# A change to a kernel

A Trainium2 kernel in raw Bass. Each change is traced through the code before it is run; then its result is given, and at the end why.

## The inputs

From the reference program:

~~~python
D_MODEL = 1024
BATCH = 1
SEQ = 256
DEPTH = 1
A_HEADS = 4
A_HEAD_DIM = 128
IDX_HEADS = 8
IDX_DIM = 64
TOPK_MAX = 256
B_HEADS = 4
B_KEY_DIM = 128
B_VAL_DIM = 128
B_CHUNK = 64
C_HEADS = 4
C_Q_RANK = 384
C_KV_RANK = 256
C_NOPE = 128
C_ROPE = 64
C_V = 128
ROPE_THETA = 10000.0
REL_BUCKETS = 32
REL_MAX_DIST = 128
D_FF = -(-8 * D_MODEL // (3 * 256)) * 256
QBLOCK = 128
EPS = 1e-6
N_BRANCH = 3
NEG_BIG = -1e30
LB_FLOOR = 1e-30
A_WIDTH = A_HEADS * A_HEAD_DIM
B_WIDTH = B_HEADS * B_VAL_DIM
C_WIDTH = C_HEADS * C_V
IN_SPLITS = (A_HEADS * A_HEAD_DIM, A_HEAD_DIM, A_HEAD_DIM,
             IDX_HEADS * IDX_DIM, IDX_DIM, IDX_HEADS,
             B_HEADS * B_KEY_DIM, B_HEADS * B_KEY_DIM,
             B_HEADS * B_VAL_DIM, B_HEADS * B_VAL_DIM,
             C_Q_RANK, C_KV_RANK, C_ROPE,
             N_BRANCH * D_MODEL)
IN_COLS = sum(IN_SPLITS)
PLE_DIM = 256
HEAD_DIM = 64
FOX_HEADS = 8
SB_HEADS = 8
FOX_WIDTH = FOX_HEADS * HEAD_DIM
D_FF_2 = 2816
def setup_inputs(seed=0):
    out = dict(first_inputs(seed))
    for name, value in second_inputs(seed + 1).items():
        if name != "x":
            out[name + "_2"] = value
    return out
def setup_inputs(seed=0):
    import zlib
    import numpy as np
    out = dict(_drawn_inputs(seed))
    spreads = {}
    factors = {'mla_q_norm': 8.0,
     'mla_kv_norm': 8.0,
     'hgrn_out_norm': 8.0,
     'attn_norm': 3.34,
     'ffn_norm': 5.05,
     'final_norm': 2.706,
     'ffn1_norm_2': 2.786,
     'forget_bias_2': 45.888,
     'q_norm_2': 8.0,
     'k_norm_2': 8.0,
     'ffn2_norm_2': 3.329,
     'ple_norm_2': 54.144}
    for name, (base, spread) in spreads.items():
        noise = np.random.default_rng([zlib.crc32(name.encode()), seed]).standard_normal(out[name].shape)
        drawn = base * np.exp(spread * noise) if base else spread * noise
        out[name] = __import__('jax').numpy.asarray(drawn.astype(out[name].dtype))
    for name, factor in factors.items():
        out[name] = (out[name] * factor).astype(out[name].dtype)
    return out
~~~

## The kernel

This version passes the check below. Parts that the changes do not touch are left out, as marked.

~~~python
from contextlib import ExitStack
import numpy as np
import concourse.bass as bass
from concourse import mybir
F32 = mybir.dt.float32
F32R = mybir.dt.float32r
I32 = mybir.dt.int32
ACT = mybir.ActivationFunctionType
ALU = mybir.AluOpType
AX = mybir.AxisListType
P = 128
T = 256
# ... lines 13 to 36 left out
N_CONST = C_SEL + P * FOX_H
# ... lines 38 to 85 left out
def stream_plan():
# ... lines 87 to 95 left out
    add("w_bi", 2, full, full // 2)
# ... lines 97 to 118 left out
TILES, FIRST = stream_plan()
BLOCKS, ENDS = {}, {}
def plan_blocks():
    n = 0
    g = FIRST
    plan = [("kpe_ik", 2, lambda i: 0), ("iq", 4, lambda i: 1 + i // 2), ("avw", 2, lambda i: 3),
            ("projT_b", 14, lambda i: 4 + i // 2), ("bq", 4, lambda i: g["w_projT_c"] + i // 2),
            ("bi", 2, lambda i: g["w_bi"] + 1), ("bg", 4, lambda i: g["w_projT_d"] + i // 2),
            ("gates1a", 8, lambda i: g["w_gates1a"] + i // 2),
            ("q_c", 6, lambda i: g["w_qb"] + i // 3), ("kv_c", 6, lambda i: g["w_kvb"]),
            ("gates1b", 16, lambda i: g["w_gates1b"] + i // 2), ("up1", 24, lambda i: g["w_up1"] + i // 4),
# ... lines 130 to 132 left out
            ("fvl", 4, lambda i: g["w_fvl"] + 1), ("qk2", 16, lambda i: g["w_qk2"] + i // 2),
            ("sv", 2, lambda i: g["w_sv"] + 1), ("gates2", 16, lambda i: g["w_gates2"] + i // 2),
# ... lines 135 to 138 left out
        BLOCKS[name] = n
# ... lines 140 to 146 left out
def order_of_work():
    o, tile = [], [0]
    def tiles(n):
        for _ in range(n):
# ... lines 151 to 210 left out
    tiles(1); steps("sb_x01", "fox_p10", "fox_o0", "sb_t01", "sb_s10")
    tiles(1); steps("fox_t10", "sb_o0", "fox_s11", "sb_m10")
    tiles(1); steps("sb_x10", "fox_p11", "sb_t10", "sb_s11")
    tiles(1); steps("fox_t11", "sb_m11")
# ... lines 215 to 239 left out
def build(nc, a, out_t):
    with ExitStack() as ctx:
        sems = {}
        def S(name):
            if name not in sems:
                sems[name] = ctx.enter_context(nc.semaphore(name))
            return sems[name]
# ... lines 247 to 258 left out
        con = fixed("con", (N_CONST,))
# ... lines 260 to 272 left out
        ident = con[:, C_ID:C_ID + P]
        ones = con[:, C_ONE:C_ONE + P]
        ones64 = con[:, C_ONE64:C_ONE64 + P]
        swap = con[:, C_SWAP:C_SWAP + P]
# ... lines 277 to 357 left out
        gates2 = arena("gates2", 6144, (16, T))
# ... lines 359 to 384 left out
        acc = [ctx.enter_context(nc.psum_tensor(f"acc{i}", [P, 512], F32)) for i in range(4)]
# ... lines 386 to 396 left out
        def causal(tt, c0):
            return con[:, c0 + (P if tt == 0 else 0):c0 + T]
# ... lines 399 to 413 left out
        LATE_BLOCK = {b + k: (s, k) for s, (_, b) in RESIDUAL_OF.items() for k in range(KD)}
# ... lines 415 to 417 left out
        TOKEN_MAJOR = {BLOCKS[b] + k for b, ks in (("avw", (0, 1)), ("bi", (0, 1)), ("kv_c", (4, 5)),
                                                   ("fvl", (0, 1, 2, 3)), ("sv", (0, 1))) for k in ks}
# ... lines 420 to 422 left out
        def _(sp):
            e = EARLY_CONST
            sp.dma_start(con[:, 0:e], a["consts"][:, 0:e]).then_inc(S("con_loaded"), 16)
# ... lines 426 to 435 left out
                    .then_inc(S("pos_loaded"), 16)
            sp.dma_start(relb[R_DIF:R_DIF + BUCKETS, :], a["rel_bias"].rearrange("(b h) -> b h", h=A_H))\
                .then_inc(S("rel_loaded"), 16)
            sp.dma_start(raw[:, 1, 0:TILES[1][2]], a["w_projT_a"][1]).then_inc(S("w_loaded1"), 16)
            sp.dma_start(con[:, e:], a["consts"][:, e:]).then_inc(S("masks_loaded"), 16)
            def load(src, slot, n, lo_needed):
                sp.wait_ge(S("w_lo"), lo_needed)
                sp.dma_start(raw[:, slot, 0:n], src).then_inc(S(f"w_loaded{slot}"), 16)
            def load_run(name, count):
                g0 = FIRST[name]
                n = TILES[g0][2]
                with sp.Fori(0, count // 2) as i:
                    for j in range(2):
                        load(a[name][i * 2 + j], j, n, i * 4 + 2 * (g0 + j) - 2)
            def place_bias(tt):
                sp.wait_ge(S("bias_staged"), tt + 1)
                ks, c0 = P * (tt + 1), P * tt
                for m in range(4):
                    sp.dma_start(bias[m::4, :, c0:c0 + ks], stage[tt][:, ks * m:ks * m + ks])\
                        .then_inc(S("bias_placed"), 16)
            done = set()
            for g, (name, i, n, _) in enumerate(TILES):
                if name[2:4] in ("gu", "dn"):
                    if name not in done:
                        done.add(name)
                        load_run(name, KF if "gu" in name else 16)
                    if name == "w_gu0" and i == KF - 1:
                        sp.wait_ge(S("block_freed"), BLOCKS["gu0"] + 1)
                        sp.dma_start(fb[:], a["forget_bias"].partition_broadcast(P)).then_inc(S("fb_loaded"), 16)
                    if name == "w_gu2" and i == KF - 1:
                        sp.wait_ge(S("block_freed"), BLOCKS["gu2"] + 1)
                        sp.dma_start(praw[:], a["pT"].rearrange("k p t -> p k t")).then_inc(S("p_loaded"), 16)
                    continue
                if g >= 2:
                    load(a[name][i], g % 2, n, 2 * g - 2)
                if g in (7, 11):
                    place_bias(0 if g == 7 else 1)
            for k in range(KD):
                sp.wait_ge(S("out_ready"), k + 1)
                sp.dma_start(out_t[k], x[:, k, :]).then_inc(S("stored"), 16)
            sp.wait_ge(S("stored"), 16 * KD)
        @block.tensor
        def _(pe):
            def mm(out, w, m, start, stop):
                return nc.tensor.matmul(out, w, m, start=start, stop=stop, skip_group_check=True)
            def one_region(bank, hi, lo, h, first, last):
                mm(bank[:, 0:T], hi, h[:, 0:T], first, False)
                mm(bank[:, 0:T], hi, h[:, T:2 * T], False, False)
                return mm(bank[:, 0:T], lo, h[:, 0:T], False, last)
            def block_t(slot, c0, n_k, n, h, k0=0, first=True, last=True):
                for k in range(n_k):
                    c = c0 + k * P
                    m = one_region(acc[n % 4], whi[:, slot, c:c + P], wlo[:, slot, c:c + P], h[:, k0 + k, :],
                                   first and k == 0, last and k == n_k - 1)
                return m
            def block_n(slot, c0, pitch, width, n_k, n, h, tt, k0=0, first=True, last=True):
                out = acc[n % 4][:, 0:width]
                for k in range(n_k):
                    c = c0 + k * pitch
                    hi_t = h[:, k0 + k, P * tt:P * tt + P]
                    lo_t = h[:, k0 + k, T + P * tt:T + P * tt + P]
                    mm(out, hi_t, whi[:, slot, c:c + width], first and k == 0, False)
                    mm(out, hi_t, wlo[:, slot, c:c + width], False, False)
                    m = mm(out, lo_t, whi[:, slot, c:c + width], False, last and k == n_k - 1)
                return m
            def half_ready(g, half):
                pe.wait_ge(S("w_lo"), 2 * g + half + 1)
            def first_tile(g, n):
                bank_free(n + 1)
                half_ready(g, 1)
                mixed = g in MS_BEFORE
                src = (ms1 if TILES[g][0] == "w_out1" else ms2) if mixed else hs
                for k in range(KD):
                    if mixed:
                        pe.wait_ge(S("ms_lo"), MS_BEFORE[g] + k + 1)
                    else:
                        pe.wait_ge(S("hs_lo"), HS_BEFORE[g] + k + 1)
                    for b in range(2):
                        c = (b * KD + k) * P
                        m = one_region(acc[(n + b) % 4], whi[:, g % 2, c:c + P], wlo[:, g % 2, c:c + P],
# ... lines 516 to 521 stand in the diff
                pe.wait_ge(S("squares_added"), (KD - 2) * (i + 1))
                mm(t[:, 0, :], ones, sq_sum[:], True, False)
                pe.wait_ge(S("square"), KD * (i + 1))
                m = mm(t[:, 0, :], ones, sq_ring[:, (KD - 1) % 2, :], False, True)
                if name == "norm2":
                    pe.wait_ge(S("squares2_added"), KD - 2)
                    mm(t[:, 1, :], ones, sq_sum2[:], True, False)
                    pe.wait_ge(S("square2"), KD)
                    m = mm(t[:, 1, :], ones, sq_ring2[:, (KD - 1) % 2, :], False, True)
                m.then_inc(S("t_full"), 1)
            def bank_free(n):
                if n >= 4:
                    pe.wait_ge(S("block_freed"), n - 3)
            def mixer_split(name, branch):
                if (name, branch) == ("w_up1", 1):
                    pe.wait_ge(S("hgrn_split"), 1)
                else:
                    last = {"w_up1": ("dsa_o", None, "mla_o"), "w_up2": ("fox_o1", "sb_o1")}[name][branch]
                    pe.wait_ge(S("a_freed"), TURN_A[last] + 1)
            def tile(g):
                name, i, _, _ = TILES[g]
                slot = g % 2
                first_of = {"w_projT_a": (BLOCKS["kpe_ik"], 2), "w_projT_b": (BLOCKS["projT_b"], 2),
                            "w_projT_c": (BLOCKS["bq"], 2), "w_projT_d": (BLOCKS["bg"], 2),
                            "w_gates1a": (BLOCKS["gates1a"], 2),
                            "w_gates1b": (BLOCKS["gates1b"], 2), "w_out1": (BLOCKS["out1"], 2),
                            "w_qk2": (BLOCKS["qk2"], 2), "w_gates2": (BLOCKS["gates2"], 2),
                            "w_out2": (BLOCKS["out2"], 2), "w_pg": (BLOCKS["pgp"], 2)}
                if (g in HS_BEFORE or g in MS_BEFORE) and name != "w_fvl":
                    first_tile(g, first_of[name][0])
                    if name == "w_pg":
                        square_sums("norm6")
                elif name in first_of:
                    n0, per = first_of[name]
                    for b in range(per):
                        n = n0 + per * i + b
                        bank_free(n)
                        half_ready(g, b)
                        src = {"w_out1": ms1, "w_out2": ms2}.get(name, hs)
                        block_t(slot, b * KD * P, KD, n, src).then_inc(S("block_done"), 1)
                elif name in ("w_up1", "w_up2"):
                    n0, src = (BLOCKS["up1"], osplit) if name == "w_up1" else (BLOCKS["up2"], osplit2)
                    if i % 2 == 0:
                        mixer_split(name, i // 2)
                    for b in range(4):
                        n = n0 + 4 * i + b
                        bank_free(n)
                        half_ready(g, b // 2)
                        block_t(slot, b * 4 * P, 4, n, src[i // 2]).then_inc(S("block_done"), 1)
                elif name == "w_avw":
                    n0 = BLOCKS["avw"]
                    bank_free(n0 + 1)
                    for half in range(2):
                        half_ready(g, half)
                        for tt in range(NT):
                            m = block_n(slot, half * 4 * AVW, AVW, AVW, 4, n0 + tt, hs, tt, 4 * half,
                                        half == 0, half == 1)
                            if half:
                                m.then_inc(S("block_done"), 1)
# ... lines 581 to 586 stand in the diff
                        for tt in range(NT):
                            m = block_n(slot, half * 1024, 512, 512, 2, n0 + tt, hs, tt, 4 * i + 2 * half,
                                        i == 0 and half == 0, i == 1 and half == 1)
                            if half and i:
                                m.then_inc(S("block_done"), 1)
                    if i == 0:
                        m.then_inc(S("part_done"), 1)
                elif name == "w_fvl":
                    n0 = BLOCKS["fvl"]
                    if i == 0:
                        bank_free(n0 + 3)
                    for half in range(2):
                        half_ready(g, half)
                        pe.wait_ge(S("hs_lo"), HS_BEFORE[FIRST[name]] + 4 * i + 2 * half + 2)
                        for tt in range(NT):
                            for what in range(2):
                                m = block_n(slot, half * 2 * FVL + 512 * what, FVL, (512, FOX_H)[what], 2,
                                            n0 + 2 * what + tt, hs, tt, 4 * i + 2 * half,
                                            i == 0 and half == 0, i == 1 and half == 1)
                    if i == 0:
                        m.then_inc(S("part_done"), 1)
                    else:
# ... lines 609 to 614 stand in the diff
                        bank_free(n)
                        half_ready(g, b // 2)
                        block_t(slot, b * 3 * P, 3, n, cqs).then_inc(S("block_done"), 1)
                elif name == "w_kvb":
                    for b in range(4):
                        n = BLOCKS["kv_c"] + b
                        bank_free(n)
                        half_ready(g, 0)
                        block_t(slot, b * 2 * P, 2, n, ckvs).then_inc(S("block_done"), 1)
                    half_ready(g, 1)
                    for tt in range(NT):
                        n = BLOCKS["kv_c"] + 4 + tt
                        bank_free(n)
                        block_n(slot, 1024, 512, 512, 2, n, ckvs, tt).then_inc(S("block_done"), 1)
                elif name == "w_pp":
                    pe.wait_ge(S("p_split"), 2)
                    for b in range(KD):
                        n = BLOCKS["pgp"] + 8 + b
                        bank_free(n)
                        half_ready(g, b // 4)
                        block_t(slot, b * 2 * P, 2, n, ps).then_inc(S("block_done"), 1)
                else:
                    raise AssertionError(name)
            def gate_up(f):
                g0, n0 = FIRST[f"w_gu{f}"], BLOCKS[f"gu{f}"]
                first_tile(g0, n0)
                square_sums(("norm1", "norm2", "norm5")[f])
                for b in range(2):
                    bank_free(n0 + 2 + b)
                    half_ready(g0 + 1, b)
                    block_t((g0 + 1) % 2, b * KD * P, KD, n0 + 2 + b, hs).then_inc(S("block_done"), 1)
                with pe.Fori(1, KF // 2) as i:
                    for j in range(2):
                        for b in range(2):
                            pe.wait_ge(S("block_freed"), i * 4 + (n0 + 2 * j + b - 3))
                            pe.wait_ge(S("w_lo"), i * 4 + (2 * (g0 + j) + b + 1))
                            block_t((g0 + j) % 2, b * KD * P, KD, n0 + 2 * j + b, hs).then_inc(S("block_done"), 1)
            def down(f):
                g0, n0 = FIRST[f"w_dn{f}"], BLOCKS[f"dn{f}"]
                half = KF // 2
                with pe.Fori(0, 2) as i:
                    for o in range(4):
                        n, g = n0 + o, g0 + 2 * o
                        pe.wait_ge(S("block_freed"), i * 4 + (n - 3))
                        for part in range(2):
                            pe.wait_ge(S("hid_lo"), KF * f + half * (part + 1))
                            pe.wait_ge(S("w_lo"), i * 16 + (2 * (g + part) + 1))
                            block_t((g + part) % 2, 0, 6, n, hid, half * part, part == 0, False)
                            pe.wait_ge(S("w_lo"), i * 16 + (2 * (g + part) + 2))
                            m = block_t((g + part) % 2, 6 * P, 5, n, hid, half * part + 6, False, part == 1)
                            m.then_inc(S("block_done" if part else "part_done"), 1)
            def have(*blocks):
                pe.wait_ge(S("block_freed"), max(blocks) + 1)
            def take(step):
                if step in TURN_A and TURN_A[step]:
                    pe.wait_ge(S("a_freed"), TURN_A[step])
                return area_a
            def take_t(step):
                if TURN_T[step]:
                    pe.wait_ge(S("t_freed"), TURN_T[step])
                return area_t
            flat = lambda v: v.rearrange("p a b -> p (a b)")
            def attend(step, pt0, pt1, value, turned, per_pair):
                pe.wait_ge(S("t_freed"), TURN_T[turned] + 1)
                o = take(step)
                for j in range(4):
                    h = j if step == "dsa_o" else HEAD_OF_SLOT[j]
                    if per_pair is None:
                        dst = o[:, h, :]
                    else:
                        dst = o[cols(h), h // 2, :]
                    mm(dst, value(0, h), pt0[:, j, :], True, False)
                    m = mm(dst[:, P:T], value(1, h), pt1[:, j, :], False, True)
                m.then_inc(S("a_full"), 1)
            def transposes(step, probs, tt, tag, turn):
                pe.wait_ge(S(tag), turn)
                t = flat(take_t(step))
                for c in range(tt + 1):
                    for h in range(4):
                        m = nc.tensor.transpose(t[:, 512 * c + P * h:512 * c + P * (h + 1)],
                                                probs[:, h, P * c:P * (c + 1)], ident)
                m.then_inc(S("t_full"), 1)
            def level(step):
                lv = int(step[3:])
                pe.wait_ge(S("level_e"), lv + 1)
                o = take(step) if step in TURN_A else take_t(step)
                for h in range(B_H):
                    for tt in range(NT):
                        at_ = slice(T * h + P * tt, T * h + P * tt + P)
                        if lv == 0:
                            w, m_ = hk[:, at_], flat(bq)[:, at_]
                        else:
                            w = m_ = he[lv % 2][:, at_]
                        m = mm(o[:, h, queries(tt)], w, m_, True, True)
                m.then_inc(S("a_full" if step in TURN_A else "t_full"), 1)
            def bias_sums(i):
                if i in (0, 2):
                    take_t("bias1" if i == 0 else "bias5")
                if i == 0:
                    pe.wait_ge(S("drel_split"), 1)
                pe.wait_ge(S("mask_made"), i + 1)
                t = flat(area_t)
                for piece in range(4):
                    if i < 2:
                        c, bank = 4 * i + piece, 0
                    else:
                        c, bank = 2 * (i - 2) + piece // 2, piece % 2
                    out, at_ = t[:, 512 * bank:512 * bank + 512], slice(28 - 4 * c, 156 - 4 * c)
                    m = mask[i % 2][:, 512 * piece:512 * piece + 512]
                    mm(out, zhi[:, at_], m, c == 0, False)
                    ins = mm(out, zlo[:, at_], m, False, c == 7)
                ins.then_inc(S("t_full" if i in (1, 5) else "mask_used"), 1)
            def step(name):
                if name == "drel":
                    pe.wait_ge(S("masks_loaded"), 16)
                    pe.wait_ge(S("rel_loaded"), 16)
                    t = take_t(name)
                    mm(t[:, 0, 0:A_H], con[R_DIF:R_DIF + BUCKETS, C_SEL:C_SEL + P], relb[R_DIF:R_DIF + BUCKETS, :],
                       True, True).then_inc(S("t_full"), 1)
                elif name.startswith("bias"):
                    bias_sums(int(name[4:]))
# ... lines 736 to 747 stand in the diff
                    o = take(name)
                    for j in range(4):
                        h = 4 * hg + HEAD_OF_SLOT[j]
                        m = mm(o[:, j, 0:keys(tt)], iq[cols(h), h // 2, queries(tt)], ik[cols(h), 0:keys(tt)],
                               True, True)
                    m.then_inc(S("a_full"), 1)
                elif name.startswith("dsa_s"):
                    tt = int(name[5])
                    have(BLOCKS["projT_b"] + 4)
                    o = take(name)
                    for h in range(A_H):
                        m = mm(o[:, h, 0:keys(tt)], aq[:, h, queries(tt)], ak[:, 0:keys(tt)], True, True)
                    m.then_inc(S("a_full"), 1)
                elif name.startswith("dsa_t"):
                    transposes(name, d_p, int(name[5]), "dsa_probs", int(name[5]) + 1)
                elif name == "dsa_o":
                    attend(name, d_pt0, d_pt1, lambda c, h: av[:, c, :], "dsa_t1", None)
                elif name == "mla_norm":
                    pe.wait_ge(S("mla_squares"), 1)
                    t = take_t(name)
                    for k in range(5):
                        m = mm(t[:, k // 3, :], ones, nsq[:, k, :], k in (0, 3), k in (2, 4))
                    m.then_inc(S("t_full"), 1)
                elif name == "rope_k":
                    have(BLOCKS["kpe_ik"])
                    o = take(name)
                    mm(o[:, 0, :], swap, kpe[:], True, True).then_inc(S("a_full"), 1)
                elif name == "rope_q":
                    have(BLOCKS["q_c"] + 5)
                    o = take(name)
                    for j in range(2):
                        m = mm(o[:, j, :], swap, qpe[:, j, :], True, True)
                    m.then_inc(S("a_full"), 1)
                elif name.startswith("mla_s"):
                    tt = int(name[5])
                    have(BLOCKS["kv_c"] + 5)
                    pe.wait_ge(S("rope_done"), 3)
                    o = take(name)
                    for j, h in enumerate(HEAD_OF_SLOT):
                        mm(o[:, j, 0:keys(tt)], qn[:, h, queries(tt)], kn[:, h, 0:keys(tt)], True, False)
                        m = mm(o[:, j, 0:keys(tt)], qpe[cols(h), h // 2, queries(tt)], kpe[cols(h), 0:keys(tt)],
                               False, True)
                    m.then_inc(S("a_full"), 1)
                elif name.startswith("mla_t"):
# ... lines 792 to 797 stand in the diff
                    pe.wait_ge(S("level_e"), 9)
                    o = take(name)
                    for h in range(B_H):
                        m = mm(o[:, h, 0:P], he[0][:, T * h:T * h + P], he[0][:, T * h + P:T * h + T], True, True)
                    m.then_inc(S("a_full"), 1)
                elif name == "hgrn_o":
                    pe.wait_ge(S("hgrn_merged"), 9)
                    o = take(name)
                    for h in range(B_H):
                        for tt in range(NT):
                            v = slice(P * h, P * h + P)
                            m = mm(o[:, h, queries(tt)], bi[:, tt, v], h0[:, h, queries(tt)], True, tt == 0)
                            if tt:
                                m = mm(o[:, h, queries(1)], bi[:, 0, v], h1[:, h, :], False, True)
                    m.then_inc(S("a_full"), 1)
                elif name == "hgrn_n":
                    pe.wait_ge(S("hgrn_squares"), 1)
                    t = flat(take_t(name))
                    for j in range(2):
                        m = mm(t[:, 512 * j:512 * j + 512], ones, hx[0][:, 512 * j:512 * j + 512], True, True)
                    m.then_inc(S("t_full"), 1)
                elif name in ("norm_fq", "norm_fk"):
                    pe.wait_ge(S("head_squares"), 1)
                    t = flat(take_t(name))
                    first = 0 if name == "norm_fq" else 4 * T
                    for j in range(2):
                        m = mm(t[:, 512 * j:512 * j + 512], ones64,
                               flat(n2sq)[:, first + 512 * j:first + 512 * j + 512], True, True)
                    m.then_inc(S("t_full"), 1)
                elif name == "forget":
                    pe.wait_ge(S("masks_loaded"), 16)
                    pe.wait_ge(S("log_forget"), 1)
                    t = take_t(name)
                    tri = con[:, C_TRI:C_TRI + T]
                    mm(t[0:FOX_H, 0, :], flog[:, 0, :], tri, True, False)
                    mm(t[0:FOX_H, 0, P:T], flog[:, 1, :], tri[:, 0:P], False, True).then_inc(S("t_full"), 1)
# ... lines 834 to 839 stand in the diff
                        pe.wait_ge(S("t_freed"), TURN_T["forget"] + 1)
                    else:
                        have(BLOCKS["qk2"] + 15)
                    o = take(name)
                    for j in range(4):
                        h = 4 * hg + HEAD_OF_SLOT[j]
                        dst = o[:, j, 0:keys(tt)]
                        m = mm(dst, q[cols(h), h // 2, queries(tt)], k[cols(h), h // 2, 0:keys(tt)], True, not fox)
                        if fox:
                            m = mm(dst, con[0:FOX_H, C_SEL + P * h:C_SEL + P * h + P], negf[0:FOX_H, 0:keys(tt)],
                                   False, True)
                    m.then_inc(S("a_full"), 1)
# ... lines 852 to 858 stand in the diff
                    v = fv if fox else sv
                    attend(name, f_pt0 if fox else s_pt0, f_pt1 if fox else s_pt1,
                           lambda c, h: v[:, c, HD * (4 * hg + h):HD * (4 * hg + h + 1)],
                           f"fox_t{hg}1" if fox else f"sb_t{hg}1", 0)
            pe.wait_ge(S("con_loaded"), 16)
            for kind, what in ORDER:
                if kind == "tile":
                    tile(what)
                elif kind == "step":
                    step(what)
                elif "gu" in what:
                    gate_up(int(what[-1]))
                else:
                    down(int(what[-1]))
        def softmax_columns(tag):
            i = 12 * ("dsa", "mla", "fox").index(tag)
            return st[:, i:i + 4], st[:, i + 4:i + 8], st[:, i + 8:i + 12]
        def softmaxes_before(step):
            return int(step[5]) * (2 if step.startswith("fox") else 1) + (int(step[6]) if step[6:] else 0)
        SUM_DEST = {}
        def dest(first, views):
            for k, v in enumerate(views):
                SUM_DEST[BLOCKS[first] + k if isinstance(first, str) else first + k] = v
        dest("kpe_ik", [kpe[:], ik[:]])
        dest("iq", [iq[:, k, :] for k in range(4)])
        dest("projT_b", [ak[:]] + [aq[:, k, :] for k in range(4)] + [cq[:, k, :] for k in range(3)]
             + [ckv[:, k, :] for k in range(2)] + [bf[:, k, :] for k in range(4)])
        dest("bq", [bq[:, k, :] for k in range(4)])
        dest("bg", [bg[:, k, :] for k in range(4)])
        dest("q_c", [qn[:, k, :] for k in range(4)] + [qpe[:, k, :] for k in range(2)])
        dest("kv_c", [kn[:, k, :] for k in range(4)])
        dest("gates1a", [gates[:, k, :] for k in range(8)])
        dest("gates1b", [gates[:, k, :] for k in range(8, 24)])
        dest("up1", [mixed1[:, k, :] if k < KD else up1[:, k % 4, :] for k in range(24)])
        dest("qk2", [qk2[:, k, :] for k in range(16)])
        dest("gates2", [gates2[:, k, :] for k in range(16)])
        dest("up2", [mixed2[:, k, :] if k < KD else up2[:, k % 4, :] for k in range(16)])
        dest("pgp", [pg[:, k, :] for k in range(8)] + [pp[:, k % 2, :] for k in range(8)])
        RESIDUAL = {BLOCKS[b] + k: (k, 1.0 if b in ("out1", "dn0") or b == "out2" else 0.5)
                    for b in ("out1", "dn0", "dn1", "out2", "dn2") for k in range(KD)}
        ENDING = {}
        for n_, g_ in ENDS.items():
            ENDING.setdefault(g_, []).append(n_)
        @block.scalar
        def _(act):
            def fn(out, in_, f, **kw):
                return nc.scalar.activation(out, in_, f, **kw)
            def link(ins):
                link.n += 1
                ins.then_inc(S("act_step"), 1)
                act.wait_ge(S("act_step"), link.n)
            link.n = 0
            flat = lambda v: v.rearrange("p a b -> p (a b)")
            def split_high(g, half):
                if g >= len(TILES):
                    return
                _, _, n, mid = TILES[g]
                if half == 0:
                    act.wait_ge(S(f"w_loaded{g % 2}"), 16 * (g // 2 + 1))
                    if g >= 2:
                        s, v = free_value(g - 2)
                        act.wait_ge(S(s), v)
                c = slice(0, mid) if half == 0 else slice(mid, n)
                fn(whi[:, g % 2, c], raw[:, g % 2, c], ACT.Copy).then_inc(S("w_hi"), 1)
            def square(n):
                i, k = SQUARED[n]
                act.wait_ge(S("block_freed"), n + 1)
                if k >= 2 or i:
                    act.wait_ge(S("squares_added"), (KD - 2) * i + (max(k - 2, 1) if k >= 2 else 0))
                if i and k < 2:
                    act.wait_ge(S("t_full"), TURN_T[SUMMED_NORMS[i - 1]] + 1)
                fn(sq_ring[:, k % 2, :], x[:, k, :], ACT.Square).then_inc(S("square"), 1)
                if SUMMED_NORMS[i] == "norm2":
                    if k >= 2:
                        act.wait_ge(S("squares2_added"), max(k - 2, 1))
                    g = VEC["final_norm"] + k
                    fn(sq_ring2[:, k % 2, :], x[:, k, :], ACT.Square, scale=vec[:, g:g + 1])\
                        .then_inc(S("square2"), 1)
            def residual_used(n):
                if n in LATE_BLOCK:
# ... lines 939 to 951 left out
            def tile(g):
# ... lines 953 to 957 left out
                for n in blocks:
                    if n in SQUARED and SQUARED[n][1]:
                        residual_used(n - 1)
                    if n in SUM_DEST and n not in GATED and n < BLOCKS["pgp"]:
                        act.wait_ge(S("block_done"), n + 1)
                        fn(SUM_DEST[n], acc[n % 4][:, 0:T], ACT.Copy).then_inc(S("copied"), 1)
# ... lines 964 to 966 left out
            def gate_up(f):
                g0, n0 = FIRST[f"w_gu{f}"], BLOCKS[f"gu{f}"]
                def split_next(t, j, half):
# ... lines 970 to 973 left out
                    act.wait_ge(S("block_done"), t * 2 + (n0 + half - 1))
# ... lines 975 to 977 left out
                def body(t, j, first=False, second=False, last=False):
# ... lines 979 to 982 left out
                    if not first:
                        act.wait_ge(S("block_freed"), t * 2 + (n0 - 1))
# ... lines 985 to 988 left out
                    if not first:
                        act.wait_ge(S("block_freed"), t * 2 + n0)
# ... lines 991 to 1023 left out
            def exps(tag, sc, p, tt, n):
                neg, sums, _ = softmax_columns(tag)
# ... lines 1026 to 1047 left out
            def step(name):
# ... lines 1049 to 1082 left out
                elif name.startswith(("dsa_p", "mla_p", "fox_p")):
                    tag, tt = name[:3], int(name[-1])
                    _, _, rec = softmax_columns(tag)
# ... lines 1086 to 1137 left out
                elif name.startswith("gate_sigmoid"):
                    first_block, b = name[12] == "1", int(name[14])
                    before = BLOCKS["gates2"] if not first_block else BLOCKS["gates1b"] - KD
                    act.wait_ge(S("block_freed"), before + (b + 1) * KD)
                    v = flat((gates if first_block else gates2)[:, 8 * b:8 * b + 8, :])
# ... lines 1143 to 1160 left out
                elif name == "log_forget":
                    act.wait_ge(S("block_freed"), BLOCKS["fvl"] + 4)
# ... lines 1163 to 1209 left out
        def _(dve):
# ... lines 1211 to 1217 left out
            def split_low(g, half):
                if g >= len(TILES):
                    return
                _, _, n, mid = TILES[g]
# ... lines 1222 to 1226 left out
            def read_block(n):
# ... lines 1228 to 1237 left out
                bank = acc[n % 4]
                if n in RESIDUAL:
                    k, scale = RESIDUAL[n]
                    if n in LATE_BLOCK and LATE_BLOCK[n][0] in ("norm1", "norm5"):
                        v.scalar_tensor_tensor(x[:, k, :], bank[:, 0:T], scale, x[:, k, :], ALU.mult, ALU.add)\
                            .then_inc(S("block_freed"), 1)
                    else:
                        t = tmp[:, n % 4, :]
                        link(v.tensor_tensor(t, bank[:, 0:T], xr[:], ALU.mult))
# ... lines 1247 to 1250 left out
                elif n in GATED:
# ... lines 1252 to 1255 left out
                    g = gates[:, u, :] if u < 24 else gates2[:, u - 24, :]
                    v.tensor_tensor(SUM_DEST[n], bank[:, 0:T], g, ALU.mult).then_inc(S("block_freed"), 1)
                elif n in SUM_DEST and n < BLOCKS["pgp"] + 8:
                    v.tensor_tensor(SUM_DEST[n], bank[:, 0:T], xr[:], ALU.mult).then_inc(S("block_freed"), 1)
                elif n in SUM_DEST:
                    k = n - BLOCKS["pgp"] - 8
                    dve.wait_ge(S("ple_gate"), 1)
                    v.tensor_tensor(pp[:, k % 2, :], bank[:, 0:T], pg[:, k, :], ALU.mult)\
# ... lines 1264 to 1266 left out
                elif n - BLOCKS["avw"] in (0, 1):
                    tt = n - BLOCKS["avw"]
                    v.tensor_copy(av[:, tt, :], bank[:, 0:P])
                    v.tensor_copy(iw[:, tt, :], bank[:, P:AVW]).then_inc(S("block_freed"), 1)
                elif n - BLOCKS["fvl"] in (2, 3):
                    dve.wait_ge(S("fb_loaded"), 16)
                    v.tensor_tensor(flog[:, n - BLOCKS["fvl"] - 2, :], bank[:, 0:FOX_H], fb[:], ALU.add)\
                        .then_inc(S("block_freed"), 1)
                else:
                    for name, buf, first in (("bi", bi, 0), ("kv_c", vc, 4), ("fvl", fv, 0), ("sv", sv, 0)):
                        if n - BLOCKS[name] - first in (0, 1):
                            v.tensor_copy(buf[:, n - BLOCKS[name] - first, :], bank[:, :])\
# ... lines 1279 to 1289 left out
            def gate_up(f):
                g0, n0 = FIRST[f"w_gu{f}"], BLOCKS[f"gu{f}"]
# ... lines 1292 to 1299 left out
                def gate(t, j):
                    dve.wait_ge(S("block_done"), t * 2 + (n0 + 1))
                    v.tensor_tensor(gbuf[:, j, :], acc[(n0 + 2 * j) % 4][:, 0:T], xr[:], ALU.mult)\
                        .then_inc(S("block_freed"), 1)
                def gated(t, j):
                    dve.wait_ge(S("block_done"), t * 2 + (n0 + 2))
                    dve.wait_ge(S("silu"), t + (KF * f + 1))
                    v.tensor_tensor(hbuf[:, j, :], acc[(n0 + 2 * j + 1) % 4][:, 0:T], sbuf[:, j, :], ALU.mult)\
# ... lines 1308 to 1374 left out
            def row_max(tag, sc, tt):
                neg, _, _ = softmax_columns(tag)
# ... lines 1377 to 1383 left out
            def bucket_mask(i):
# ... lines 1385 to 1391 left out
                v.scalar_tensor_tensor(mask[i % 2][:].rearrange("p (q s) -> p q s", q=n),
                                       posf[:, 0:ks].unsqueeze(1).to_broadcast([P, n, ks]), con[:, C_THR:C_THR + 1],
                                       posqf[:, tt, q0:q0 + n].unsqueeze(2).to_broadcast([P, n, ks]),
                                       ALU.add, ALU.is_le).then_inc(S("mask_made"), 1)
            def bucket_steps():
# ... lines 1397 to 1399 left out
                v.tensor_tensor(zval[:, :, :], area_t[:, 0, 0:A_H].unsqueeze(1).to_broadcast([P, 4, A_H]),
                                con[:, C_BM:C_BM + 4].unsqueeze(2).to_broadcast([P, 4, A_H]), ALU.mult)\
# ... lines 1402 to 1473 left out
            def decayed(lv):
# ... lines 1475 to 1478 left out
                kl, _ = level_parts(hk[:], half)
                _, qr = level_parts(flat(bq[:, :, :]), half)
                v.tensor_tensor(el, el, kl, ALU.mult)
                v.tensor_tensor(er, er, qr, ALU.mult).then_inc(S("level_e"), 1)
            def step(name):
# ... lines 1484 to 1506 left out
                elif name.startswith(("dsa_p", "mla_p", "fox_p")):
                    tag = name[:3]
                    _, sums, rec = softmax_columns(tag)
# ... lines 1510 to 1568 left out
                elif name.startswith("lev") and not name.startswith("level"):
# ... lines 1570 to 1572 left out
                    m = con[:, C_LEV + P * lv:C_LEV + P * (lv + 1)].bitcast(I32).unsqueeze(1)
# ... lines 1574 to 1604 left out
                elif name == "log_forget":
                    dve.wait_ge(S("forget_log"), 1)
                    dve.wait_ge(S("block_freed"), BLOCKS["fvl"] + 4)
# ... lines 1608 to 1637 left out
            def tables():
                two_pi = [6.28125, 1.9350051879882812e-03, 3.01991598196e-07]
                magic = 1.5 * 2 ** 23
                link(v.tensor_scalar(ang[:], posf[:], con[:, C_INVF:C_INVF + 1], None, ALU.mult))
# ... lines 1642 to 1654 left out
                link(v.tensor_scalar(sin[:], sin[:], con[:, C_SIGN:C_SIGN + 1], None, ALU.mult))
# ... lines 1656 to 1707 left out
            dve.wait_ge(S("con_loaded"), 16)
# ... lines 1709 to 1723 left out
        def _(pool):
# ... lines 1725 to 1769 left out
def kernel(**inputs):
# ... lines 1771 to 1796 left out
    a["w_bi"] = chunked(bi, 4)
# ... lines 1798 to 1830 left out
    for name, n, c, _ in TILES:
# ... lines 1832 to 1843 left out
~~~

## The check

Each version is built for the chip and then run in the instruction-level simulator with its race detector on. The run must end, and the outputs must be finite and agree with the reference within bounds. A version can fail by a data race, a semaphore race, a deadlock, NaN or inf, wrong values, a read of memory that it has not written, or a refusal by the build. The simulator fills memory that was never written with NaN and refuses most reads of bytes that still belong to an earlier tile.

## Change 1, to the kernel above

~~~diff
--- before.py
+++ after.py
@@ -516,6 +516,9 @@
                                        src[:, k, :], k == 0, k == KD - 1)
                         if k == KD - 1:
                             m.then_inc(S("block_done"), 1)
+            def keep_warm(bank, n):
+                for _ in range(n):
+                    mm(acc[bank][:, T:2 * T], ones, con[:, 0:T], True, True)
             def square_sums(name):
                 t = take_t(name)
                 i = SUMMED_NORMS.index(name)
@@ -581,6 +584,8 @@
                 elif name in ("w_bi", "w_sv"):
                     n0 = BLOCKS[name[2:]]
                     if i == 0:
+                        if name == "w_bi":
+                            keep_warm((n0 + 2) % 4, 5)
                         bank_free(n0 + 1)
                     for half in range(2):
                         half_ready(g, half)
@@ -609,6 +614,7 @@
                         m.then_inc(S("block_done"), 4)
                 elif name == "w_qb":
                     if i == 0:
+                        keep_warm(BLOCKS["q_c"] % 4, 9)
                         pe.wait_ge(S("mla_split"), 1)
                     for b in range(3):
                         n = BLOCKS["q_c"] + 3 * i + b
@@ -736,12 +742,16 @@
                 elif name in NORMS:
                     if name == "norm0":
                         t = take_t(name)
+                        pe.wait_ge(S("con_loaded"), 16)
+                        keep_warm(0, 12)
                         for k in range(KD):
                             pe.wait_ge(S("direct_square"), k + 1)
                             m = mm(t[:, 0, :], ones, sq[:, k, :], k == 0, k == KD - 1)
                         m.then_inc(S("t_full"), 1)
+                        keep_warm(0, 8)
                     elif name == "norm4":
                         square_sums(name)
+                        keep_warm((BLOCKS["fvl"] + 2) % 4, 11)
                 elif name.startswith("idx"):
                     tt, hg = int(name[3]), int(name[4])
                     have(BLOCKS["iq"] + 1 + 2 * hg)
@@ -792,6 +802,7 @@
                     transposes(name, m_p, int(name[5]), "mla_probs", int(name[5]) + 1)
                 elif name == "mla_o":
                     attend(name, m_pt0, m_pt1, lambda c, h: vc[:, c, P * h:P * h + P], "mla_t1", None)
+                    keep_warm(BLOCKS["gates1b"] % 4, 6)
                 elif name.startswith("lev") and not name.startswith("level"):
                     level(name)
                 elif name == "far":
@@ -834,6 +845,8 @@
                 elif name.startswith(("fox_s", "sb_s")):
                     fox = name[0] == "f"
                     hg, tt = int(name[-2]), int(name[-1])
+                    if name in ("sb_s10", "fox_s11"):
+                        keep_warm(BLOCKS["gates2"] % 4, 6 if name == "sb_s10" else 3)
                     q, k = (fq, fk) if fox else (sq_, sk_)
                     if fox:
                         pe.wait_ge(S("fox_normed"), 2)
@@ -852,7 +865,11 @@
                 elif name.startswith(("fox_t", "sb_t")):
                     fox = name[0] == "f"
                     hg, tt = int(name[-2]), int(name[-1])
+                    if name == "sb_t01":
+                        keep_warm(BLOCKS["gates2"] % 4, 3)
                     transposes(name, f_p if fox else s_z, tt, "fox_probs" if fox else "sb_probs", 2 * hg + tt + 1)
+                    if name == "fox_t11":
+                        keep_warm(BLOCKS["gates2"] % 4, 5)
                 elif name.startswith(("fox_o", "sb_o")):
                     fox = name[0] == "f"
                     hg = int(name[-1])
~~~

### Trace

1. Hunks in order.
- New helper `keep_warm(bank, n)`: n matmuls, `ones` by `con[:, 0:T]`, into `acc[bank][:, T:2 * T]`, start and stop True, with no wait and no increment.
- `w_bi`, i == 0: 5 into bank (n0+2)%4, before `bank_free(n0 + 1)`.
- `w_qb`, i == 0: 9 into `BLOCKS["q_c"] % 4`, before `mla_split`.
- norm0: a `con_loaded` wait, 12 into bank 0, then 8 more after the sums. norm4: 11 into (fvl+2)%4.
- `mla_o`: 6 into gates1b%4, after the attend.
- `sb_s10` 6, `fox_s11` 3, `sb_t01` 3, all before the step's own waits; `fox_t11` 5, after its transposes. All go into gates2%4.

2. Operands. `ones` and `con[:, 0:T]` are slices of one tensor, so their dtypes match. The stationary operand is 128 columns and the moving one 256. The output is 256 fp32, bytes 1024 to 2047 of a 2 KiB bank, so it stays in one bank. Are the con bytes loaded? `pe.wait_ge(S("con_loaded"), 16)` stands before the ORDER loop, so norm0's new wait is redundant and cannot hang. The value of `EARLY_CONST` is left out. The load covers `con[:, 0:e]`, and `ones` was already read under this semaphore, but that e is at least 256 is not shown.

3. Block numbers from the printed plan: kpe_ik 0-1, iq 2-5, avw 6-7, projT_b 8-21, bq 22-25, bi 26-27, bg 28-31, gates1a 32-39, q_c 40-45, kv_c 46-51, gates1b 52-67. A block n lives in bank n%4. `bank_free(n)` waits for block_freed >= n-3, so it proves blocks up to n-4 read.

4. Accumulation bits. A matmul with start True clears the written bits of the whole bank on its quadrants, as the Trainium skill's PSUM page states, whichever columns it writes. Is any group open in the target bank? At `w_bi` i == 0 nothing of bi has started, and the target is another bank. At `w_qb` i == 0 the first group opens later. gates1b and gates2 blocks are finished inside one `block_t` call, so a step cannot land inside one. Bits cleared in a finished bank do no harm, because every next group begins with start True. Data at 0:T is untouched.

5. norm4 could be the exception: fvl keeps four groups open from tile 0 to tile 1. If the step stood between them, the group at fvl+2 would lose its partial sum. fvl waits on `hs_lo`, and its readers take the bank unscaled (`v.tensor_copy(buf...)`, or an add of `fb` for fvl+2 and fvl+3), so its hs is already normalised and norm4 comes before it. `square_sums` waits `square` to KD*(i+1), and each square follows `act.wait_ge(S("block_freed"), n + 1)`. The last residual block has thus been read, and every bank is idle. This call is sound.

6. norm0, 12 and 8 into bank 0. No block has been computed, since kpe_ik needs the normalised input. Block 0 later writes bank 0 on the same queue, and matmuls complete in program order. Sound.

7. `w_bi`: n0 = 26, target bank 28%4 = 0. Its last user is block 24. The last block issued by bq is 25, after `bank_free(25)`, which is block_freed >= 22. That proves blocks 0 to 21 read, and says nothing of 24. The new matmuls stand before `bank_free(27)`, and even that wait, 24, would prove only blocks up to 23. Block 24's reader takes `bank[:, 0:T]` after `block_done`, which TensorE gives and does not wait on. Steps between the bq and bi tiles are in left-out lines, so an indirect order there cannot be excluded.

8. `w_qb`: bank 40%4 = 0, last user block 36. `bank_free(39)` gives block_freed >= 36, so blocks 0 to 35. Block 36 needs 37, one short. The `mla_split` wait comes after the warm matmuls. Intervening steps are again unseen.

9. The second layer has printed order: tile A, then sb_x01, fox_p10, fox_o0, sb_t01, sb_s10; tile B, then fox_t10, sb_o0, fox_s11; tile C, then sb_x10, fox_p11, sb_t10, sb_s11; tile D, then fox_t11. `sb_s10` needs all of qk2. With 8 gates2 tiles of two blocks, these tiles are gates2 ones as far as the printed lines suggest. Tile k uses banks (G+2k)%4 and the next, where G is gates2's first block, so even tiles use the target bank.

10. Parity even for B and D: after D issues blocks n and n+1, with n in the target bank, the waits are block_freed >= n-2 and then those of fox_t11. That step waits `fox_probs` at 4, produced by fox_p11, which is listed before tile D, and `take_t` for an earlier turn. Nothing shown requires D's block n to be read. The five new matmuls then write the bank while a reader may be in columns 0:T.

11. Parity even for A and C: after A comes fox_o0, which waits on fox_t01's turn, older than A. Then `sb_t01` runs its 3 matmuls before waiting on `sb_probs`. Block n of A is in the target bank and its reading is not proven. So one of the two parities is hit whichever holds, on the premise of step 9.

12. `mla_o`: bank 52%4 = 0. `attend` waits t_freed of mla_t1 and an a_freed turn; neither is a block_freed wait. If gates1b tiles stand just before it, the same opening exists. The order is left out.

13. Do disjoint columns save these? The columns written, 256 to 511, do not meet 0:T, and the chosen banks avoid the 512-wide bi, kv_c, fv and sv blocks. The PSUM page says a TensorE write and a VectorE or ScalarE read of one bank and quadrant at the same time collide even at disjoint columns, with an error and wrong reads. It asks for ordering by bank. All four quadrants are touched by both sides here.

14. Deadlock and semaphores: no increments were added, and the one new wait is already met, so neither arises. Values written at T:2T are never read: the full-width token-major blocks rewrite all 512 columns with start True first.

15. Weighing. The sound calls are norm0 and norm4. The calls at w_bi, w_qb and in the gates2 steps write a bank whose previous block is not shown read, which gives a PSUM bank conflict between TensorE and the reading engine. What keeps a pass possible is a checker that compares bytes only, or unseen steps that order the readers. The forecast is a bank conflict, met first around `w_bi` or `w_qb`, otherwise in the gates2 steps.

Verdict before the run: it fails with a data race (chance of passing: 36 in 100).

### Result

The version failed with a data race.

~~~text
PsumBankConflict: PSUM bank conflict (core 0): PE WRITE(acc0) and the earlier Activation READ(acc0) both use PSUM bank 0, partitions 0-31, and nothing orders them: the earlier instruction is Activation instruction #89 and engine PE is only synchronized with Activation instructions through #79.
Prior Instruction I-6888 : ACT Activation wait:S[block_done]>=25 out=[dt.float32@bq_91_set+512:[[1024, 128], [1, 256]]] in=[dt.float32@acc0_set:[[512, 128], [1, 256]], 0, 1, 0] func=ActivationFunctionType.Copy  update:S[copied]++1
Current Instruction I-1354 :  PE Matmult out=[dt.float32@acc0_set+256:[[512, 128], [1, 256]]] in=[dt.float32@con_54_set:[[3592, 128], [1, 256]], dt.float32@con_54_set:[[3592, 128], [1, 128]]] start_tensor_calc=True stop_tensor_calc=True tile_size=(128, 128) tile_position=(0, 0) 
~~~

## Trying a fix

Step 7 found it: `block_done` >= 25 and `bq` offset 512 identify block 24's Activation read of `acc0`; the PE write at `acc0`+256 is `w_bi`'s filler. Steps 8 and 10 to 12 suspect the same slip. Each filler needs the next block's bank and its `block_freed` wait.

~~~diff
--- before.py
+++ after.py
@@ -533,5 +533,10 @@
                     m = mm(t[:, 1, :], ones, sq_ring2[:, (KD - 1) % 2, :], False, True)
                 m.then_inc(S("t_full"), 1)
+            def warm_next(count):
+                n = bank_free.n + 1
+                pe.wait_ge(S("block_freed"), n - 3)
+                keep_warm(n % 4, count)
             def bank_free(n):
+                bank_free.n = n
                 if n >= 4:
                     pe.wait_ge(S("block_freed"), n - 3)
@@ -586,5 +591,5 @@
                     if i == 0:
                         if name == "w_bi":
-                            keep_warm((n0 + 2) % 4, 5)
+                            warm_next(5)
                         bank_free(n0 + 1)
                     for half in range(2):
@@ -615,5 +620,5 @@
                 elif name == "w_qb":
                     if i == 0:
-                        keep_warm(BLOCKS["q_c"] % 4, 9)
+                        warm_next(9)
                         pe.wait_ge(S("mla_split"), 1)
                     for b in range(3):
@@ -803,5 +808,5 @@
                 elif name == "mla_o":
                     attend(name, m_pt0, m_pt1, lambda c, h: vc[:, c, P * h:P * h + P], "mla_t1", None)
-                    keep_warm(BLOCKS["gates1b"] % 4, 6)
+                    warm_next(6)
                 elif name.startswith("lev") and not name.startswith("level"):
                     level(name)
@@ -847,5 +852,5 @@
                     hg, tt = int(name[-2]), int(name[-1])
                     if name in ("sb_s10", "fox_s11"):
-                        keep_warm(BLOCKS["gates2"] % 4, 6 if name == "sb_s10" else 3)
+                        warm_next(6 if name == "sb_s10" else 3)
                     q, k = (fq, fk) if fox else (sq_, sk_)
                     if fox:
@@ -867,8 +872,8 @@
                     hg, tt = int(name[-2]), int(name[-1])
                     if name == "sb_t01":
-                        keep_warm(BLOCKS["gates2"] % 4, 3)
+                        warm_next(3)
                     transposes(name, f_p if fox else s_z, tt, "fox_probs" if fox else "sb_probs", 2 * hg + tt + 1)
                     if name == "fox_t11":
-                        keep_warm(BLOCKS["gates2"] % 4, 5)
+                        warm_next(5)
                 elif name.startswith(("fox_o", "sb_o")):
                     fox = name[0] == "f"
~~~

At `w_bi`, `bank_free.n` is 25, so the filler takes bank 2 after `block_freed` >= 23, which covers block 22. Each later filler likewise takes the next block's bank after the count that block needs. The new risk is a deadlock, where a reader of an older block waits for the step being delayed; the shared order makes that unlikely. The `norm4` filler is unchanged and rests on the square waits. A pass is likely. Chance of passing: 88 in 100.

The patched version passed the check.

The pass confirms that these waits and banks satisfy the checker at all the moved fillers and bring no deadlock; it was not run on a chip, and no hunk was tested alone. The patch cures the fault, giving up fillers before their bank's wait. "Each filler needs the next block's bank" is false: the `norm4` filler keeps its own, and a moved filler could keep its old bank under a wait that covers that bank's last block. The forecast's "shared order" rests on left-out lines.

## Why change 1 failed

The deciding rule is from the Trainium skill's PSUM page: two engines may not use one bank and quadrant unordered, even at disjoint columns. Before the change, `bank_free`, or in the loops of `gate_up` and `down` the same `block_freed` count, stood ahead of each block's first matmul, so the bank's previous reader had finished.

A chip would be harmed too when the accesses overlap: the page gives a `PSUM_COLLISION` error and wrong reads for TensorE writes against ScalarE reads.

The trace in hindsight. The forecast was right. Steps 7 and 13 decided it, and both hold. The failing run settles two doubts: no left-out step orders block 24's reader before the `w_bi` matmuls, and the checker does not compare bytes only. Step 8 names a possible second fault, at `w_qb`, where the printed waits are one block short; the failing run stopped before it, so it is not confirmed. Steps 9 to 12 rested on guessed tile identities and left-out order. The patched version keeps those calls but gives them another bank rule and a wait, so its pass does not show whether the old calls raced. Step 2's doubt about `EARLY_CONST` is answered by the pass: the `norm0` fillers are unchanged there, and their reads of `con[:, 0:T]` under `con_loaded` were not refused.

To carry over. When dummy matmuls are added to a rotating set of PSUM banks, take the number of the last block in the target bank on the quadrants written, and check that a wait already passed on TensorE proves that block read, or add one, whichever columns are written.
